# Retimed side work in the input-projection phase: Fourier groups, key and query rotation, first attention loads

A Trainium2 kernel in Tile, reviewed for correctness before it was run.

## The reference

~~~python
import jax, jax.numpy as jnp
from jax import lax
import numpy as np
D_MODEL = 2048
BATCH = 1
SEQ = 512
DEPTH = 1
DEC_BATCH = 1
DEC_SEQ = 256
PAST_LEN = 128
MIX_WIDTH = D_MODEL
F_WIDTH = MIX_WIDTH // 2
F_GROUPS = 8
F_CH = F_WIDTH // F_GROUPS
A_WIDTH = MIX_WIDTH - F_WIDTH
HEAD_DIM = 64
N_Q_HEADS = A_WIDTH // HEAD_DIM
N_KV_HEADS = 4
GQA_GROUP = N_Q_HEADS // N_KV_HEADS
KV_WIDTH = N_KV_HEADS * HEAD_DIM
IN_WIDTH = F_WIDTH + A_WIDTH + 2 * KV_WIDTH
WINDOW = 128
BLOCK = 128
ROPE_THETA = 10000.0
D_FF = 4 * D_MODEL
EPS = 1e-6
NEG_INF = -1e30
kernel_name = "hymba_fnet_swa_encoder"
def rmsnorm(x, g):
    xf = x.astype(jnp.float32)
    y = xf * lax.rsqrt(jnp.mean(xf * xf, axis=-1, keepdims=True) + EPS)
    return (y * g.astype(jnp.float32)).astype(x.dtype)
def rope_tables(seq_len):
    inv_freq = 1.0 / (ROPE_THETA ** (jnp.arange(0, HEAD_DIM, 2, dtype=jnp.float32) / HEAD_DIM))
    pos = jnp.arange(seq_len, dtype=jnp.float32)
    ang = pos[:, None] * inv_freq[None, :]
    ang = jnp.concatenate([ang, ang], axis=-1)
    return jnp.cos(ang), jnp.sin(ang)
def apply_rope(x, cos, sin):
    half = HEAD_DIM // 2
    x1, x2 = x[..., :half], x[..., half:]
    rot = jnp.concatenate([-x2, x1], axis=-1)
    c = cos[None, :, None, :].astype(x.dtype)
    s = sin[None, :, None, :].astype(x.dtype)
    return x * c + rot * s
def fourier_mix(zf, w_f):
    spec = jnp.fft.fft2(zf.astype(jnp.float32), axes=(1, 3), norm='ortho')
    re = spec.real.astype(zf.dtype)
    return jnp.einsum('bsgc,gcd->bsgd', re, w_f)
def window_attention(q, k, v, sink):
    B, S = q.shape[0], q.shape[1]
    nb = S // BLOCK
    qb = q.reshape(B, nb, BLOCK, N_KV_HEADS, GQA_GROUP, HEAD_DIM)
    pad = ((0, 0), (BLOCK, BLOCK), (0, 0), (0, 0))
    kp = jnp.pad(k, pad).reshape(B, nb + 2, BLOCK, N_KV_HEADS, HEAD_DIM)
    vp = jnp.pad(v, pad).reshape(B, nb + 2, BLOCK, N_KV_HEADS, HEAD_DIM)
    kb = jnp.concatenate([kp[:, :-2], kp[:, 1:-1], kp[:, 2:]], axis=2)
    vb = jnp.concatenate([vp[:, :-2], vp[:, 1:-1], vp[:, 2:]], axis=2)
    scale = HEAD_DIM ** -0.5
    s = jnp.einsum('bnqhgd,bnkhd->bnhgqk', qb, kb).astype(jnp.float32) * scale
    blk = jnp.arange(nb)[:, None] * BLOCK
    qpos = blk + jnp.arange(BLOCK)[None, :]
    kpos = blk - BLOCK + jnp.arange(3 * BLOCK)[None, :]
    valid = (jnp.abs(qpos[:, :, None] - kpos[:, None, :]) <= WINDOW) \
        & (kpos >= 0)[:, None, :] & (kpos < S)[:, None, :]
    s = jnp.where(valid[None, :, None, None, :, :], s, NEG_INF)
    sink_l = sink.astype(jnp.float32).reshape(N_KV_HEADS, GQA_GROUP)[None, None, :, :, None, None]
    m = jnp.maximum(jnp.max(s, axis=-1, keepdims=True), sink_l)
    p = jnp.exp(s - m)
    p = p / (jnp.sum(p, axis=-1, keepdims=True) + jnp.exp(sink_l - m))
    o = jnp.einsum('bnhgqk,bnkhd->bnqhgd', p.astype(v.dtype), vb)
    return o.reshape(B, S, N_Q_HEADS, HEAD_DIM)
def hybrid_layer(x, ln_mix_g, w_in, w_fourier, attn_sink, out_norm_fourier_g,
                 out_norm_attn_g, w_out, ln_mlp_g, w_up, w_down):
    B, S, _ = x.shape
    h = rmsnorm(x, ln_mix_g)
    z = h @ w_in
    o1 = F_WIDTH
    o2 = o1 + A_WIDTH
    o3 = o2 + KV_WIDTH
    zf = z[..., :o1].reshape(B, S, F_GROUPS, F_CH)
    q = z[..., o1:o2].reshape(B, S, N_Q_HEADS, HEAD_DIM)
    k = z[..., o2:o3].reshape(B, S, N_KV_HEADS, HEAD_DIM)
    v = z[..., o3:].reshape(B, S, N_KV_HEADS, HEAD_DIM)
    of = fourier_mix(zf, w_fourier).reshape(B, S, F_WIDTH)
    cos, sin = rope_tables(S)
    q = apply_rope(q, cos, sin)
    k = apply_rope(k, cos, sin)
    oa = window_attention(q, k, v, attn_sink).reshape(B, S, A_WIDTH)
    mixed = jnp.concatenate([rmsnorm(of, out_norm_fourier_g), rmsnorm(oa, out_norm_attn_g)], axis=-1)
    x = x + mixed @ w_out
    h = rmsnorm(x, ln_mlp_g)
    u = jax.nn.relu(h @ w_up)
    x = x + (u * u) @ w_down
    return x
def setup_inputs(seed: int = 0) -> dict:
    key = jax.random.key(seed)
    ks = jax.random.split(key, 16)
    f32 = jnp.float32
    nrm = lambda k, shape, s: jax.random.normal(k, shape, f32) * s
    return {
        'x_prompt': nrm(ks[0], (BATCH, SEQ, D_MODEL), 1.0),
        'x_sample': nrm(ks[1], (DEC_BATCH, DEC_SEQ, D_MODEL), 1.0),
        'ln_mix_g': 1.0 + nrm(ks[2], (DEPTH, D_MODEL), 0.02),
        'w_in': nrm(ks[3], (DEPTH, D_MODEL, IN_WIDTH), D_MODEL ** -0.5),
        'w_fourier': nrm(ks[4], (DEPTH, F_GROUPS, F_CH, F_CH), F_CH ** -0.5),
        'attn_sink': nrm(ks[5], (DEPTH, N_Q_HEADS), 0.5),
        'out_norm_fourier_g': 1.0 + nrm(ks[6], (DEPTH, F_WIDTH), 0.02),
        'out_norm_attn_g': 1.0 + nrm(ks[7], (DEPTH, A_WIDTH), 0.02),
        'w_out': nrm(ks[8], (DEPTH, MIX_WIDTH, D_MODEL), MIX_WIDTH ** -0.5),
        'ln_mlp_g': 1.0 + nrm(ks[9], (DEPTH, D_MODEL), 0.02),
        'w_up': nrm(ks[10], (DEPTH, D_MODEL, D_FF), D_MODEL ** -0.5),
        'w_down': nrm(ks[11], (DEPTH, D_FF, D_MODEL), D_FF ** -0.5),
        'ln_final_g': 1.0 + nrm(ks[12], (D_MODEL,), 0.02),
    }
def trunk(x, ln_mix_g, w_in, w_fourier, attn_sink, out_norm_fourier_g,
          out_norm_attn_g, w_out, ln_mlp_g, w_up, w_down, ln_final_g):
    for l in range(DEPTH):
        x = hybrid_layer(x, ln_mix_g[l], w_in[l], w_fourier[l], attn_sink[l],
                         out_norm_fourier_g[l], out_norm_attn_g[l], w_out[l],
                         ln_mlp_g[l], w_up[l], w_down[l])
    return rmsnorm(x, ln_final_g)
def reference(x_prompt, x_sample, ln_mix_g, w_in, w_fourier, attn_sink,
              out_norm_fourier_g, out_norm_attn_g, w_out, ln_mlp_g, w_up,
              w_down, ln_final_g):
    y_prompt = trunk(x_prompt, ln_mix_g, w_in, w_fourier, attn_sink, out_norm_fourier_g,
                     out_norm_attn_g, w_out, ln_mlp_g, w_up, w_down, ln_final_g)
    y_sample = trunk(x_sample, ln_mix_g, w_in, w_fourier, attn_sink, out_norm_fourier_g,
                     out_norm_attn_g, w_out, ln_mlp_g, w_up, w_down, ln_final_g)
    return (y_prompt, y_sample)
_drawn_inputs = setup_inputs
def setup_inputs(seed=0):
    import zlib
    import numpy as np
    out = dict(_drawn_inputs(seed))
    spreads = {}
    factors = {'attn_sink': 8.0,
     'out_norm_fourier_g': 5.141,
     'out_norm_attn_g': 5.351,
     'ln_mlp_g': 3.671,
     'ln_final_g': 2.914}
    for name, (base, spread) in spreads.items():
        noise = np.random.default_rng([zlib.crc32(name.encode()), seed]).standard_normal(out[name].shape)
        drawn = base * np.exp(spread * noise) if base else spread * noise
        out[name] = __import__('jax').numpy.asarray(drawn.astype(out[name].dtype))
    for name, factor in factors.items():
        out[name] = (out[name] * factor).astype(out[name].dtype)
    return out
~~~

## The kernel before

This version passed the check below.

Parts that the change does not touch are left out, as marked.

~~~python
import heapq
import math
from contextlib import ExitStack
import numpy as np
import concourse.bass as bass
import concourse.tile as tile
from concourse import mybir
from concourse._compat import with_exitstack
F32 = mybir.dt.float32
F32R = mybir.dt.float32r
BF16 = mybir.dt.bfloat16
AF = mybir.ActivationFunctionType
ALU = mybir.AluOpType
AX = mybir.AxisListType
PSUM = bass.MemoryType.PSUM
DRAM = bass.MemoryType.DRAM
P = 128
D = 2048
SEQ = 512
DSEQ = 256
T = SEQ + DSEQ
NM = T // P
NK = D // P
DFF = 8192
NFF = DFF // P
FG = 8
NH = 16
NKV = 4
HD = 64
IN_W = 2560
EPS = 1e-6
HALF = T // 2
NEG = -1e30
@with_exitstack
def hybrid_encoder(ctx: ExitStack, tc: tile.TileContext, a: dict):
# ... lines 36 to 39 left out
    cpool = ctx.enter_context(tc.tile_pool(name="cpool", bufs=1))
    wpool = ctx.enter_context(tc.tile_pool(name="wpool", bufs=1))
    dpool = ctx.enter_context(tc.tile_pool(name="dpool", bufs=1, space=DRAM))
    ident = cpool.tile([P, P], F32, tag="ident", name="ident")
    ones = cpool.tile([P, P], F32, tag="ones", name="ones")
    nc.vector.memset(ones[:], 1.0)
    mhalf = cpool.tile([P, 8], F32, tag="mhalf", name="mhalf")
    nc.vector.memset(mhalf[:], -0.5)
    def edge(pool):
        pool.tile([P, 56], F32, tag="edge", name="edge")
    def stat(name, w=NM):
        return cpool.tile([P, w], F32, tag=name, name=name)
# ... lines 52 to 60 left out
    def wload(src, na, nb, pool=wpool, bufs=2):
        raw = pool.tile([P, na, nb], F32, tag="raw", name="raw", bufs=bufs)
        nc.sync.dma_start(raw[:], src)
        return raw
    def wsplit(raw, g=None):
        hi = wpool.tile(raw.shape, F32R, tag="wh", name="wh", bufs=4)
        lo = wpool.tile(raw.shape, F32R, tag="wl", name="wl", bufs=4)
# ... lines 68 to 88 left out
    zf_d = [dpool.tile([P, T], F32, tag=f"zf{i}", name=f"zf{i}") for i in range(FG)]
    zk_d = [dpool.tile([P, T], F32, tag=f"zk{i}", name=f"zk{i}") for i in range(2)]
    zq_d = [dpool.tile([2 * P, T], F32, tag=f"zq{i}", name=f"zq{i}") for i in range(NKV)]
    qr_d = [[dpool.tile([2 * P, T], F32, tag=f"q{c}{i}", name=f"q{c}{i}") for c in "hl"] for i in range(NKV - 1)]
    of_d = dpool.tile([FG * P, T], F32, tag="of", name="ofd")
    oa_d = [dpool.tile([NH * HD, P], F32, tag=f"oa{i}", name=f"oad{i}") for i in range(NM)]
    y1_d = [[dpool.tile([P, 512], F32, tag=f"y1_{m}_{n}", name=f"y1_{m}_{n}") for n in range(4)] for m in range(NM)]
    x1_d = [[dpool.tile([P, 512], F32, tag=f"x1_{m}_{n}", name=f"x1_{m}_{n}") for n in range(4)] for m in range(NM)]
    w1_d = {x: [[dpool.tile([P, 4, 256], F32, tag=f"{x}{g}{e}", name=f"{x}{g}{e}") for e in range(2)] for g in range(2)] for x in ("s1", "s2")}
    b11_d = [dpool.tile([P, 8, HALF], F32, tag=f"b11{o}", name=f"b11{o}") for o in "hl"]
    s_d = [[dpool.tile([P, 2, HALF], F32, tag=f"s{i}_{j}", name=f"sd{i}_{j}") for j in range(NFF // 4)] for i in range(7)]
    gall = cpool.tile([P, 3 * NK], F32, tag="gall", name="gall")
# ... lines 101 to 106 left out
    def scale_rows(tmp_pool, ps, g, bufs=None):
        tmp = tmp_pool.tile([P, 4, P], F32, tag="tmp", name="tmp", bufs=bufs)
# ... lines 109 to 117 left out
    def out_load(i):
# ... lines 119 to 121 left out
        if 4 <= i < 20 and j >= 2:
            raws[i] = ap_.tile([P, FG, P], F32, tag="ofr", name="raw", bufs=2)[:].rearrange("p (a b) t -> p a (b t)", a=2)
# ... lines 124 to 137 left out
    def load_of(m, tiles=None):
        of_raw[m] = tiles or [
            op.tile([P, FG, P], F32, tag=f"of{'hl'[m - 1]}-1", name="ofr")
            if m < 3 else ap_.tile([P, FG, P], F32, tag="ofr", name="ofr", bufs=2)
# ... lines 142 to 147 left out
    vp = vctx.enter_context(tc.tile_pool(name="vp", bufs=1, side="right", reuse_waits="tile"))
    vhl = vp.tile([P, NM, NKV, 2, HD], F32R, tag="vhl", name="vhl")
    edge(vp)
    kctx = ExitStack()
    with ExitStack() as ph:
        hp = ph.enter_context(tc.tile_pool(name="hp", bufs=1, reuse_waits="tile"))
        pp = ph.enter_context(tc.tile_pool(name="pp1", bufs=6, space=PSUM))
        xr = [[hp.tile([P, 8, HALF], F32, tag=f"xr{k}{t}", name=f"xr{k}{t}") for t in range(2)] for k in range(2)]
        xs = [hp.tile([P, 2, 8, HALF], F32R, tag=f"xs{i}", name=f"xs{i}") for i in range(2)]
        rb = hp.tile([P, T], F32, tag="rb", name="rb")
# ... lines 158 to 163 left out
        def load7(n):
# ... lines 165 to 168 left out
            for i, x in enumerate(terms7.get(s, (s,))[:2]):
                if n < 2 or i > 0:
                    raw = wpool.tile([P, 4, 256], F32, tag="raw", name="raw", bufs=2)
                else:
                    raw = hq["p"].tile([P, 4, 256], F32, tag="wr", name="wr", bufs=5)
# ... lines 174 to 189 left out
        def high7(n):
# ... lines 191 to 193 left out
            wh = wpool.tile([P, 4, 256], F32R, tag="wh", name="wh", bufs=4)
            nc.scalar.activation(wh[:], x[:], AF.Copy)
            w7[n] = wh
        def low7(n):
# ... lines 198 to 200 left out
            wl = wpool.tile([P, 4, 256], F32R, tag="wl", name="wl", bufs=4)
            nc.vector.tensor_tensor(out=wl[:], in0=x[:], in1=f32(wh[:]), op=ALU.subtract)
            w7[n] = (wh, wl)
        def product7(n):
# ... lines 205 to 208 left out
            if e == 0 and opens:
                for r in range(2):
                    tag, bufs = ("f", 2) if bank == "Y" and g == 1 else ("ps", 6)
                    ps7[bank, g, r] = pp.tile([P, 512], F32, tag=tag, name="p7", bufs=bufs)
# ... lines 213 to 221 left out
        def out7(n):
# ... lines 223 to 228 left out
            for r in range(2):
# ... lines 230 to 233 left out
                else:
                    z = hq["p"].tile([P, HALF], F32, tag=f"z{c}{t}", name="z7", bufs=2 if how else 4)
# ... lines 236 to 252 left out
        def place(x, k, t):
            fx[x] = hp.tile([P, 8, HALF], F32R, tag=f"xr{k}{t}", name=f"xf{k}{t}")[:]
        def difference(e):
            fx["d"] = hq["p"].tile([P, 4, HALF], F32, tag="d7", name="d7")[:]
# ... lines 257 to 265 left out
        high_at, low_at = {}, {}
        def step(at, n, fn):
            at.setdefault(n, []).append(fn)
        for e in range(2):
            step(high_at, e, lambda e=e: xhigh(h1, b11, e))
# ... lines 271 to 290 left out
        with tc.tile_pool(name="xp", bufs=2, reuse_waits="tile") as xp:
            wv = [xp.tile([P, 4, 256], F32, tag="raw", name="raw", bufs=4) for _ in range(4)]
            places = xs[1][:].rearrange("p o k t -> p (o k t)").rearrange("p (r o i t) -> p r o i t", r=6, o=2, i=4)
            places = [places[:, i] for i in range(6)]
            places += [xp.tile([P, 2, 4, P], F32R, tag="vt", name="vt", bufs=2)[:] for _ in range(2)]
            xhl = {}
            def load_x(m):
                xt = xp.tile([P, D], F32, tag="xt", name=f"xt{m}", bufs=3)
# ... lines 299 to 308 left out
            def v_proj(m, between=None):
                pv = pp.tile([P, 512], F32, tag="ps", name="pv")
# ... lines 311 to 326 left out
            def row_scale(m):
                dg = xp.tile([P, P], F32, tag="dg", name="dg", bufs=1)
# ... lines 329 to 331 left out
                pb = pp.tile([P, 512], F32, tag="f", name="pb", bufs=2)
# ... lines 333 to 336 left out
            gt = xp.tile([2 * 32, P], F32, tag="gt", name="gt", bufs=1)
# ... lines 338 to 342 left out
            def gains(r, n, c0):
                pg = pp.tile([P, 512], F32, tag="f", name="pg", bufs=2)
# ... lines 345 to 354 left out
            def four(m):
                pts = [pp.tile([P, 512], F32, tag="ps", name="pt") for _ in range(4)]
# ... lines 357 to 386 left out
            def idle(n):
                pw = pp.tile([P, 512], F32, tag="f", name="pw", bufs=2)
# ... lines 389 to 430 left out
        with tc.tile_pool(name="hq", bufs=1, reuse_waits="tile") as hq["p"], tc.manual_schedule(
            engines={mybir.EngineType.SP, mybir.EngineType.Activation, mybir.EngineType.DVE}
        ):
# ... lines 434 to 436 left out
            for n in range(NP7):
                for fn in high_at.get(n, ()):
                    fn()
                sum7(n + 3)
                high7(n + 3)
                low7(n + 2)
                for fn in low_at.get(n, ()):
                    fn()
                product7(n)
                out7(n - 1)
# ... lines 447 to 450 left out
        zp = ph.enter_context(tc.tile_pool(name="zp", bufs=2, reuse_waits="tile"))
        fctx = ExitStack()
        fp = fctx.enter_context(tc.tile_pool(name="fp", bufs=1, reuse_waits="tile"))
        cc = fp.tile([P, 2, P], F32, tag="cc", name="cc")
        nc.sync.dma_start(cc[:], a["c_chan"])
        tabh = fp.tile([P, 4, 256], F32R, tag="tabh", name="tabh")
        tabl = fp.tile([P, 4, 256], F32R, tag="tabl", name="tabl")
        for i in range(2):
            tab = fp.tile([P, 2, 256], F32, tag="zf", name="tab", bufs=2)
            nc.sync.dma_start(tab[:], a["c_pos"][:, 2 * i : 2 * i + 2, :])
            split(tabh[:, 2 * i : 2 * i + 2, :], tabl[:, 2 * i : 2 * i + 2, :], tab[:])
        ssf = fp.tile([P, T], F32, tag="ssf", name="ssf")
        fst = {}
        def load_group(g):
            wf = fp.tile([P, P], F32, tag="wf", name="wf", bufs=2)
            nc.sync.dma_start(wf[:], a["w_fourier"][g])
            z = fp.tile([P, T], F32, tag="zf", name="zf", bufs=2)
            nc.sync.dma_start(z[:], zf_d[g][:])
            fst[g] = (z, wf)
        def fold(g):
            z, wf = fst.pop(g)
            nc.vector.tensor_tensor(out=z[:], in0=z[:], in1=rb[:], op=ALU.mult)
            pc = pp.tile([P, 512], F32, tag="f", name="pc", bufs=2)
            cw = fp.tile([P, 2, 2, P], F32R, tag="cw", name="cw", bufs=2)
# ... lines 475 to 477 left out
            e = fp.tile([P, 320], F32, tag="fe", name="fe")
            o = fp.tile([P, 256], F32, tag="fo", name="fo")
            s = fp.tile([P, 6, P], F32, tag="fs", name="fs")
# ... lines 481 to 495 left out
            sh = fp.tile([P, 6, P], F32R, tag="sh", name="sh")
            sl = fp.tile([P, 6, P], F32R, tag="sl", name="sl")
            split(sh[:], sl[:], s[:])
            ah = fp.tile([P, 6, P], F32R, tag="ah", name="ah")
            al = fp.tile([P, 6, P], F32R, tag="al", name="al")
            fst[g] = (sh, sl, cw, ah, al)
        def stage1(g, b):
            sh, sl, cw, ah, al = fst[g]
            pa = pp.tile([P, 512], F32, tag="f", name="pa", bufs=2)
            if b == 0:
# ... lines 506 to 509 left out
                t = fp.tile([P, 2, P], F32, tag="ft", name="ft")
# ... lines 511 to 517 left out
                    nc.tensor.matmul(
                        pa[:, q * 256 + ss[0] * P : q * 256 + ss[1] * P], l[:, 2 * b + q, :],
                        cw[:, o, ss[0] : ss[1], :], start=(n == 0), stop=(n == 2),
                    )
            off, step = (0, (128, 256), (0, 384))[b]
            v = pa[:, off : off + step + 128]
            v = bass.AP(v.tensor, v.offset, [v.ap[0], [step, 2], [1, P]])
            split(ah[:, 2 * b : 2 * b + 2, :], al[:, 2 * b : 2 * b + 2, :], v)
            if b == 1:
                split(ah[0:1, 2, :], al[0:1, 2, :], pa[0:1, 0:128])
            elif b == 2:
                split(ah[0:1, 5, :], al[0:1, 5, :], pa[0:1, 256:384])
        def stage2(g):
            ah, al = fst.pop(g)[3:]
            pe = pp.tile([P, 512], F32, tag="f", name="pe", bufs=2)
            pz = pp.tile([P, 512], F32, tag="f", name="pz2", bufs=2)
            for out, terms in ((pe[:, 0:256], ((0, 0), (2, 2))), (pe[:, 256:512], ((1, 1), (3, 3))), (pz[:, 0:256], ((4, 0), (5, 2)))):
                for t, (s, w) in enumerate(terms):
                    for n, (l, r) in enumerate(((ah, tabh), (ah, tabl), (al, tabh))):
                        nc.tensor.matmul(out, l[:, s, :], r[:, w, :], start=(t == 0 and n == 0), stop=(t == 1 and n == 2))
            of = fp.tile([P, T], F32, tag="of", name="of")
            nc.scalar.copy(
                of[:, 0:512].rearrange("p (s two) -> p two s", two=2), pe[:].rearrange("p (two s) -> p two s", two=2)
            )
            nc.vector.tensor_scalar(out=of[:, 512:768], in0=pz[:, 0:256], scalar1=math.sqrt(2.0), scalar2=None, op0=ALU.mult)
            if g == 0:
                nc.gpsimd.tensor_tensor(out=ssf[:], in0=of[:], in1=of[:], op=ALU.mult)
            else:
                sq = fp.tile([P, T], F32, tag="zf", name="sq", bufs=2)
                nc.gpsimd.tensor_tensor(out=sq[:], in0=of[:], in1=of[:], op=ALU.mult)
                nc.gpsimd.tensor_tensor(out=ssf[:], in0=ssf[:], in1=sq[:], op=ALU.add)
            nc.scalar.activation(of[:], of[:], AF.Copy, scale=gcat[:, g : g + 1])
            nc.scalar.dma_start(of_d[g * P : (g + 1) * P, :], of[:])
        def fourier_norm():
            ps_r = pp.tile([P, 512], F32, tag="f", name="ps_r", bufs=2)
            for m in range(NM):
                nc.tensor.matmul(ps_r[:, m : m + 1], ssf[:, m * P : (m + 1) * P], ones[:, 0:1], start=True, stop=True)
            rsqrt_of(r1[:], ps_r[:, :NM], FG * P, NM)
            fctx.close()
        kt = {}
        def open_attention():
            kp = kt["kp"] = kctx.enter_context(tc.tile_pool(name="kp", bufs=1, side="right", reuse_waits="tile"))
            for name, shape, src in (
                ("mask", [P, 384], a["c_mask"]), ("cosr", [P, T], a["c_cos"]), ("sinr", [P, T], a["c_sin"]),
                ("sink", [P, 64], a["attn_sink"].partition_broadcast(P)),
            ):
                kt[name] = kp.tile(shape, F32, tag=name, name=name)
                nc.sync.dma_start(kt[name][:, : src.shape[1]], src)
            kt["kdh"] = kp.tile([P, NKV, T], F32R, tag="kdh", name="kdh")
            kt["kdl"] = kp.tile([P, NKV, T], F32R, tag="kdl", name="kdl")
        def rotate(x, y, t0, engine=nc.gpsimd):
            shape = x.shape
            cb, sb = (
                kt[c][: shape[0], t0].rearrange("p (o t) -> p o t", o=1).to_broadcast(shape) for c in ("cosr", "sinr")
            )
            engine.tensor_tensor(out=y, in0=y, in1=sb, op=ALU.mult)
            nc.vector.tensor_tensor(out=x, in0=x, in1=cb, op=ALU.mult)
            nc.vector.tensor_tensor(out=x, in0=x, in1=y, op=ALU.add)
        def rows2(src, s):
            t0 = slice(s * HALF, (s + 1) * HALF)
            x, y = (kt["kp"].tile([P, 1, 512], F32, tag=c, name=c, bufs=n)[:, :, :HALF] for c, n in (("rx", 2), ("ry", 2)))
            z = src[:, t0].rearrange("p (o t) -> p o t", o=1)
            nc.sync.dma_start(x, z)
            for r in range(0, P, 64):
                nc.sync.dma_start(y[r : r + 32], z[r + 32 : r + 64])
                nc.sync.dma_start(y[r + 32 : r + 64], z[r : r + 32])
            rotate(x, y, t0)
            return x[:, 0, :], t0
        def keys(i, s):
            x, t0 = rows2(zk_d[i], s)
            kdh, kdl = kt["kdh"], kt["kdl"]
            for r in range(2):
                g, rs = 2 * i + r, slice(r * HD, (r + 1) * HD)
                for h in (slice(0, 64), slice(64, 128)):
                    nc.scalar.activation(kdh[h, g, t0], x[rs], AF.Copy)
                for h in (slice(0, 64), slice(64, 128)):
                    nc.vector.tensor_tensor(out=kdl[h, g, t0], in0=x[rs], in1=f32(kdh[rs, g, t0]), op=ALU.subtract)
        def queries(g, i, s):
            rs = slice(i * P, (i + 1) * P)
            x, t0 = rows2(zq_d[g][rs], s)
            hi = kt["kp"].tile([P, 512], F32R, tag="qs", name="rh", bufs=2)[:, :HALF]
            lo = kt["kp"].tile([P, HALF], F32, tag="rl", name="rl", bufs=2)
            split(hi, lo[:], x, HD ** -0.5)
            nc.scalar.dma_start(qr_d[g][0][rs, t0], f32(hi))
            nc.scalar.dma_start(qr_d[g][1][rs, t0], lo[:])
        units = [(b, g) for b in range(NM) for g in range(NKV)]
        state = {}
        def load_q(u):
            b, g = units[u]
            t0 = slice(b * P, (b + 1) * P)
            rows = lambda src: src[:, t0].rearrange("(h d) t -> d h t", d=HD)
            x = kt["kp"].tile([P, 4, P], F32, tag="rx", name="rx", bufs=2)
            state[u] = {"x": x}
            if g < NKV - 1:
                nc.sync.dma_start(x[0:64], rows(qr_d[g][0]))
                nc.sync.dma_start(x[64:128], rows(qr_d[g][1]))
                return
            y = kt["kp"].tile([P, 4, P], F32, tag="ry", name="ry", bufs=2)
            nc.sync.dma_start(x[0:64], rows(zq_d[g]))
            nc.sync.dma_start(y[0:32], rows(zq_d[g])[32:64])
            nc.sync.dma_start(y[32:64], rows(zq_d[g])[0:32])
            state[u]["y"] = y
        def rotate_q(u):
            b, g = units[u]
            if g == NKV - 1:
                rotate(state[u]["x"][:HD], state[u].pop("y")[:HD], slice(b * P, (b + 1) * P), nc.vector)
        def split_q(u):
            x = state[u].pop("x")
            qs = state[u]["qs"] = kt["kp"].tile([P, 4, P], F32R, tag="qs", name="qs", bufs=2)
            if units[u][1] < NKV - 1:
                nc.scalar.activation(qs[:], x[:], AF.Copy)
                return
            nc.scalar.activation(qs[0:64], x[0:64], AF.Copy, scale=HD ** -0.5)
            nc.vector.scalar_tensor_tensor(
                out=qs[64:128], in0=x[0:64], scalar=HD ** -0.5, in1=f32(qs[0:64]), op0=ALU.mult, op1=ALU.subtract
            )
        todo = {}
        def after(piece, fn):
            todo.setdefault(piece, []).append(fn)
        for g in range(FG):
            p0 = 1 + g
            after(p0 - 1, lambda g=g: load_group(g))
            after(p0, lambda g=g: fold(g))
            for b in range(3):
                after(p0 + 1 + b // 2 * 0.5, lambda g=g, b=b: stage1(g, b))
            after(p0 + 2, lambda g=g: stage2(g))
        after(10.5, fourier_norm)
        after(11, open_attention)
        jobs = [lambda i=i, s=s: keys(i, s) for i in range(2) for s in range(2)]
        jobs += [lambda g=g, i=i, s=s: queries(g, i, s) for g in range(NKV - 1) for i in range(2) for s in range(2)]
        for i, fn in enumerate(jobs):
            after(11 + i // 2 * 0.5 if i < 4 else 10 + 0.5 * i, fn)
        for u in range(2):
            after(18 + 0.5 * u, lambda u=u: (load_q(u), split_q(u)))
        after(18.5, lambda: load_of(0, [kt["kp"].tile([P, 4, P], F32, tag="ry", name="ofr", bufs=2) for _ in range(2)]))
        dst = [zk_d[i][:] for i in range(2)]
        dst += [zq_d[i // 2][(i % 2) * P : (i % 2 + 1) * P, :] for i in range(8)]
        cols = [2048, 1024, 1280, 1536, 1792]
        n_in = 4 * len(cols)
        in_raw, in_w = {}, {}
        def piece_load(p):
            if p < n_in:
                j, c0 = p % 4, cols[p // 4]
                in_raw[p] = wload(w_in[:, 4 * j : 4 * j + 4, c0 : c0 + 256], 4, 256)
            elif p < n_in + 2:
                out_load(p - n_in)
        def piece_split(p):
            if p < n_in:
                in_w[p] = wsplit(in_raw.pop(p))
                piece_load(p + 2)
            else:
                out_split(p - n_in, p - n_in < 2)
        with tc.manual_schedule(engines={mybir.EngineType.SP}):
            piece_load(0)
            piece_load(1)
        piece_split(0)
        last = ExitStack()
        for piece in range(n_in):
            pair, j = divmod(piece, 4)
            if piece == n_in - 4:
                last.enter_context(tc.manual_schedule(engines={mybir.EngineType.Activation, mybir.EngineType.DVE}))
            if j == 0:
                ps = [[pp.tile([P, 512], F32, tag="ps", name="pz") for _ in range(2)] for _ in range(2)]
            piece_split(piece + 1)
            wh, wl = in_w.pop(piece)
            for c in range(2):
                cs = slice(c * P, (c + 1) * P)
                for i in range(4):
                    first, stop = j == 0 and i == 0, j == 3 and i == 3
                    for w, o, n in ((wh, 0, 0), (wh, 1, 1), (wl, 0, 2)):
                        for s in range(2):
                            nc.tensor.matmul(
                                ps[c][s][:, :HALF], w[:, i, cs], whole[j // 2][s][o][:, 4 * (j % 2) + i, :],
                                start=first and n == 0, stop=stop and n == 2,
                            )
                if c == 0:
                    for fn in todo.pop(piece - 0.5, ()):
                        fn()
                    if piece == n_in - 1:
                        piece_split(piece + 2)
                if j == 3:
                    zs = zp.tile([P, T], F32, tag="zs", name="zs")
                    for s in range(2):
                        hs = slice(s * HALF, (s + 1) * HALF)
                        nc.vector.tensor_tensor(out=zs[:, hs], in0=ps[c][s][:, :HALF], in1=rb[:, hs], op=ALU.mult)
                    (nc.gpsimd if piece == n_in - 1 else nc.scalar).dma_start(dst[2 * pair + c], zs[:])
                    if piece == n_in - 1 and c == 0:
                        piece_split(piece + 3)
            for fn in todo.pop(piece, ()):
                fn()
        assert not todo
        last.close()
    out_ctx = ExitStack()
    op = out_ctx.enter_context(tc.tile_pool(name="op", bufs=1, reuse_waits="tile"))
    att = ExitStack()
    ap_ = att.enter_context(tc.tile_pool(name="att", bufs=2, reuse_waits="tile"))
    pp3 = att.enter_context(tc.tile_pool(name="pp3", bufs=1, space=PSUM, reuse_waits="tile"))
    mask, sink, kdh, kdl = (kt[c] for c in ("mask", "sink", "kdh", "kdl"))
    def key_blocks(b):
        lo, hi = (0, 3) if b < 4 else (4, 5)
        return max(lo, b - 1), min(hi, b + 1)
    def qk(u, heads):
        b, g = units[u]
        k0, k1 = key_blocks(b)
        nk = (k1 - k0 + 1) * P
        st = state[u]
        for h in heads:
            s = tiles.pop("s", None) or pp3.tile([P, 512], F32, tag="s", name="s", bufs=3)
            st[f"s{h}"] = s
            for n, kd in enumerate((kdl, kdh)):
                nc.tensor.matmul(s[:, :nk], st["qs"][:, h, :], kd[:, g, k0 * P : k0 * P + nk], start=(n == 0), stop=(n == 1))
    def row_max(u, heads):
        b, g = units[u]
        k0, k1 = key_blocks(b)
        nk = (k1 - k0 + 1) * P
        off = (k0 - b + 1) * P
        st = state[u]
        if heads[0] == 0:
            for x, w in (("mx", 4), ("nm", 4), ("rs", 4), ("es", 4), ("p", 4 * 384)):
                st[x] = ap_.tile([P, w], F32, tag=x, name=x)
            st["p"] = st["p"][:].rearrange("p (h k) -> p h k", h=4)
        mx = st["mx"]
        for h in heads:
            s = st[f"s{h}"]
            nc.vector.tensor_tensor_reduce(
                out=st["p"][:, h, :nk], in0=s[:, :nk], in1=mask[:, off : off + nk], scale=1.0,
                scalar=sink[:, 4 * g + h : 4 * g + h + 1], op0=ALU.add, op1=ALU.max, accum_out=mx[:, h : h + 1],
            )
        hs = slice(heads[0], heads[-1] + 1)
        nc.vector.tensor_scalar(out=st["nm"][:, hs], in0=mx[:, hs], scalar1=-1.0, scalar2=None, op0=ALU.mult)
        if heads[-1] == 3:
            nc.vector.tensor_tensor(out=st["es"][:], in0=sink[:, 4 * g : 4 * g + 4], in1=mx[:], op=ALU.subtract)
    def exps(u, heads):
        b, g = units[u]
        k0, k1 = key_blocks(b)
        nk = (k1 - k0 + 1) * P
        st = state[u]
        for h in heads:
            nc.scalar.activation(
                st["p"][:, h, :nk], st["p"][:, h, :nk], AF.Exp, bias=st["nm"][:, h : h + 1],
                accum_out=st["rs"][:, h : h + 1],
            )
        if heads[-1] == 3:
            nc.scalar.activation(st["es"][:], st["es"][:], AF.Exp)
    def normalize(u):
        k0, k1 = key_blocks(units[u][0])
        nk = (k1 - k0 + 1) * P
        st = state[u]
        rs, es, p = st["rs"], st["es"], st["p"]
        nc.vector.tensor_tensor(out=rs[:], in0=rs[:], in1=es[:], op=ALU.add)
        nc.vector.reciprocal(out=rs[:], in_=rs[:])
        for h in range(4):
            nc.gpsimd.tensor_scalar(
                out=p[:, h, :nk], in0=p[:, h, :nk], scalar1=rs[:, h : h + 1], scalar2=1.0, op0=ALU.mult, op1=ALU.mult
            )
        st["pt"] = {}
    def trans(u, kb):
# ... lines 775 to 778 left out
        pt = tiles.pop("t", None) or pp3.tile([P, 512], F32, tag="t", name="t", bufs=3)
        for h in range(4):
            nc.tensor.transpose(pt[:, h * P : (h + 1) * P], st["p"][:, h, kb * P : (kb + 1) * P], ident[:])
        th = ap_.tile([P, 512], F32R, tag="th", name="th", bufs=4)
        tl = ap_.tile([P, 512], F32R, tag="tl", name="tl", bufs=4)
# ... lines 784 to 786 left out
    def pv(u, kb):
# ... lines 788 to 792 left out
        if kb == 0:
            st["o"] = pp3.tile([P, 512], F32, tag="t", name="o", bufs=3)
# ... lines 795 to 802 left out
        if last:
            os = ap_.tile([HD, 4 * P], F32, tag="os", name="os", bufs=2)
# ... lines 805 to 818 left out
    def oa_tiles(m):
        oa[m] = [
            op.tile([P, 8, P], F32R, tag=f"of{c}{m - 1}", name=f"oa{c}{m}") for c in "hl"
        ] + [op.tile([P, P], F32, tag=f"sr{m}", name="sr")]
    def load_oa(m, when=lambda dt, fn: fn(), spare=None):
        oa_tiles(m)
        oh, ol, sr = oa[m]
        if spare is None:
            raws = [op.tile([P, 4, P], F32, tag="oar", name="oar", bufs=2)[:] for _ in range(2)]
# ... lines 828 to 847 left out
    events, clock = [], [0.0, 0]
    def at(t, fn):
        clock[1] += 1
        heapq.heappush(events, (t, clock[1], fn))
    def later(dt, fn):
        at(clock[0] + dt, fn)
    def run_events(t):
        while events and events[0][0] <= t:
            clock[0], _, fn = heapq.heappop(events)
            fn()
    for u in range(len(units)):
        t = pace * u + t_first
# ... lines 860 to 865 left out
        if u + 2 < len(units):
            at(t - 3, lambda u=u: load_q(u + 2))
            at(t - 3 + t_rot, lambda u=u: rotate_q(u + 2))
            at(t - 3 + t_split, lambda u=u: split_q(u + 2))
        for kb in range(3):
            at(t + t_trans + d_trans * kb, lambda u=u, kb=kb: trans(u, kb))
# ... lines 872 to 894 left out
    ofs = [[op.tile([P, FG, P], F32R, tag=f"of{c}{m}", name=f"of{c}{m}") for c in "hl"] for m in range(NM)]
# ... lines 896 to 906 left out
    with tc.manual_schedule(engines={mybir.EngineType.SP, mybir.EngineType.Activation, mybir.EngineType.DVE, mybir.EngineType.Pool}):
        tiles = {"s": pp3.tile([P, 512], F32, tag="s", name="s", bufs=3), "t": pp3.tile([P, 512], F32, tag="t", name="t", bufs=3)}
        run_events(-0.5)
        for n in range(4):
            for m in range(NM):
                ps = pp3.tile([P, 512], F32, tag="mm", name="pm", bufs=2)
# ... lines 913 to 917 left out
                xc = ap_.tile([P, 512], F32, tag="xc", name="xc", bufs=2)
# ... lines 919 to 925 left out
    tp = tctx.enter_context(tc.tile_pool(name="tp", bufs=1, side="right", reuse_waits="tile"))
    xf = tp.tile([P, 7, 2, 4, HALF], F32R, tag="xf", name="xf")
    edge(tp)
    xq_d = dpool.tile([P, 4, 4, HALF], F32, tag="xq", name="xq")
    x2_d = [dpool.tile([P, 2, 4, HALF], F32, tag=f"x2_{i}", name=f"x2_{i}") for i in range(7)]
    bctx = ExitStack()
    bp = bctx.enter_context(tc.tile_pool(name="bp", bufs=1, side="right", reuse_waits="tile"))
# ... lines 933 to 935 left out
    def x1_factors(pt, n, mp, when=lambda dt, fn: fn()):
        cx = bp.tile([P, 8, 2, P], F32, tag="cx", name="cx", bufs=2)
# ... lines 938 to 958 left out
    NG = DFF // 512
    steps = (("a11", 0, "X"), ("a12", 1, "Z"), ("s2", 5, "X"), ("s1", 3, "Y"), ("s3", 4, "X"), ("s4", 2, "Y"), ("a22", 6, "X"))
    first_of = {"X": 0, "Z": 1, "Y": 3}
    a21_d = [dpool.tile([P, 2, HALF], F32, tag=f"a21_{g}", name=f"a21_{g}") for g in range(NG)]
    p_d = [[dpool.tile([P, 2, HALF], F32, tag=f"p{q}_{g}", name=f"pd{q}_{g}") for g in range(NG)] for q in range(4)]
# ... lines 964 to 966 left out
    def up_load(u, name):
# ... lines 968 to 972 left out
        raw = pool.tile([P, 4, 256], F32, tag=tag, name="ur", bufs=bufs)
# ... lines 974 to 976 left out
    def up_sum(u, s):
        name = steps[s][0]
        op_ = lambda out, x, y, op: nc.vector.tensor_tensor(out=uw[u, out][:], in0=uw[u, x][:], in1=uw[u, y][:], op=op)
        if s == 1:
            uw[u, "s1"] = up.tile([P, 4, 256], F32, tag="sx", name="sx", bufs=2)
            op_("s1", "a21", "a22", ALU.add)
        elif s == 2:
            uw[u, "s2"] = up.tile([P, 4, 256], F32, tag="sx", name="sx", bufs=2)
# ... lines 985 to 991 left out
    def up_high(u, s):
        raw = uw[u, steps[s][0]]
        wh = wpool.tile([P, 4, 256], F32R, tag="wh", name="wh", bufs=4)
        nc.scalar.activation(wh[:], raw[:], AF.Copy)
        ux[u, s] = (raw, wh)
    def up_low(u, s):
        raw, wh = ux[u, s]
        wl = wpool.tile([P, 4, 256], F32R, tag="wl", name="wl", bufs=4)
        nc.vector.tensor_tensor(out=wl[:], in0=raw[:], in1=f32(wh[:]), op=ALU.subtract)
        ux[u, s] = (wh, wl)
    def up_product(u, s):
        kh, g = units[u]
        _, f, bank = steps[s]
        if s == first_of[bank]:
            ups[u, bank] = pp.tile([P, 2, 512], F32, tag="ps", name="pu")
# ... lines 1007 to 1018 left out
    def up_tile(u, q, load=False):
        o = uo[u, q] = up.tile([P, 2, HALF], F32, tag="o", name="o", bufs=8)
# ... lines 1021 to 1038 left out
    def up_left(u, i, x, y, op):
        sm = uo[u, {6: C22, 4: C11}[i]] if u == len(units) - 1 and i in (4, 6) else up.tile([P, 2, HALF], F32, tag="sm", name="sm", bufs=3)
# ... lines 1041 to 1065 left out
    def up_step(u, s):
# ... lines 1067 to 1087 left out
        if i in (0, 1):
            if (i, o) == (0, 0):
                right.append(up_ctx.enter_context(tc.tile_pool(name="xs", bufs=2, side="right", reuse_waits="tile")))
            if o == 0:
                right[1].append(right[2].tile([P, 2, 4, HALF], F32R, tag="xs", name="xs"))
# ... lines 1093 to 1100 left out
    def x2_load(i):
        for c in range(2):
            xq[i, c] = up.tile([P, 2, HALF], F32, tag="o", name="xq", bufs=8)
            nc.gpsimd.dma_start(xq[i, c][:], xq_d[:, 2 * c : 2 * c + 2, i, :])
    def x2_sums(i):
        ta, tb = (up.tile([P, 2, HALF], F32, tag="o", name="xt", bufs=8) for _ in range(2))
# ... lines 1107 to 1113 left out
    def x2_split(i):
        fs, src = xq[i].pop(0)
        hi, lo = (up.tile([P, 2, HALF], F32R, tag="sm", name="xhl", bufs=3) for _ in range(2))
# ... lines 1117 to 1128 left out
    with tc.tile_pool(name="pp4", bufs=1, space=PSUM, reuse_waits="tile") as pq, tc.manual_schedule(
        engines={mybir.EngineType.Activation, mybir.EngineType.DVE, mybir.EngineType.Pool, mybir.EngineType.SP}
    ):
        yps = {}
        def turn_loads(half):
            n, mp = divmod(half, 3)
            if half:
                yp = op.tile([P, 2, 512], F32, tag=f"of{'hl'[half % 2]}5", name="yp")[:]
# ... lines 1137 to 1140 left out
            for s, m in enumerate((mp, mp + 3)):
                nc.sync.dma_start(yp[:, s, :], y1_d[m][n][:])
                pool, tag, bufs = ((bp, "xr", 1), (op, "oar", 2))[s]
                xr = pool.tile([P, 4, P], F32, tag=tag, name="xr", bufs=bufs)
# ... lines 1145 to 1152 left out
        def row_factors(mp):
            pr = pq.tile([P, 512], F32, tag="pr", name="pr", bufs=2)
# ... lines 1155 to 1158 left out
        def x1_rows(n, mp, yp, outs):
# ... lines 1160 to 1170 left out
            def factors():
                pt = pq.tile([P, 2, 512], F32, tag="pt", name="ptx", bufs=1)
# ... lines 1173 to 1182 left out
        spare = bp.tile([P, 8, 2, P], F32, tag="cx", name="cx", bufs=2)
        turn_loads(0)
        load_oa(5, lambda dt, fn: later(u_oa + dt, fn), [spare[:, 2 * i : 2 * i + 2].rearrange("p a b t -> p (a b) t") for i in range(2)])
        turn_loads(1)
        for half in range(2, 12):
# ... lines 1188 to 1195 left out
        for n in range(4):
            pieces = out_w[1, n]
            for mp in range(3):
                outs = []
                half = 3 * n + mp
                pm = pq.tile([P, 2, 512], F32, tag="mm", name="pm", bufs=2)
# ... lines 1202 to 1208 left out
    pp = ctx.enter_context(tc.tile_pool(name="pp5", bufs=4, space=PSUM, reuse_waits="tile"))
    manual = ctx.enter_context(tc.manual_schedule(engines={mybir.EngineType.Activation, mybir.EngineType.DVE}))
    pts = [(pp.tile([P, 2, 512], F32, tag="ps", name="ptx"), n, mp) for n, mp, _ in pending]
# ... lines 1212 to 1217 left out
    up = up_ctx.enter_context(tc.tile_pool(name="up", bufs=1, reuse_waits="tile"))
# ... lines 1219 to 1236 left out
    def down_piece(k, q, h, keep=False):
        kk = k % HP
        apart = kk // 4 == (0 if (q, h) == (1, 1) else 1 if (q, h, keep) == (0, 0, True) else -1)
        if apart and kk % 4 < 2:
            raw = wpool.tile([P, 1024], F32, tag="raw", name="rw", bufs=2)
        elif apart:
            raw = ep["p"].tile([P, 1024], F32, tag="re", name="re", bufs=2)
        else:
            raw = ep["p"].tile([P, 1024], F32, tag="rd", name="rd", bufs=16)
# ... lines 1246 to 1263 left out
    def square(m, n):
        jk = ep["p"].tile([P, 512], F32, tag="jk", name="jk", bufs=1)
# ... lines 1266 to 1276 left out
    def last_rows(u, ps):
# ... lines 1278 to 1280 left out
        jk = ep["p"].tile([P, 512], F32, tag="jk", name="jk", bufs=1)
# ... lines 1282 to 1286 left out
        pq = pp.tile([P, 2, 512], F32, tag="ps", name="pdq")
# ... lines 1288 to 1336 left out
    def factor_tile(u, what):
        dt = F32R if what in ("sh", "sl") else F32
        if u == 0:
            return up.tile([P, 2, HALF], dt, tag="o", name="o" + what, bufs=8)
        return ep["p"].tile([P, 2, HALF], dt, tag=what, name=what, bufs=2 if what == "s2" else 3)
# ... lines 1342 to 1349 left out
    def sums(u):
# ... lines 1351 to 1355 left out
        for t, o in ws:
            if o is not None:
                add(t, o, ALU.subtract if i in (2, 3) else ALU.add)
            wh = wpool.tile([P, 1024], F32R, tag="wh", name="wh", bufs=4)
            wl = wpool.tile([P, 1024], F32R, tag="wl", name="wl", bufs=4)
# ... lines 1361 to 1389 left out
    HP = NFF // 4
    kept, parts, ep = {}, {}, {}
    dunits = [(kh, i, j) for kh in range(2) for i in order for j in range(HP // 2)]
    UL = len(units) - 1
# ... lines 1394 to 1407 left out
    ps = [pp.tile([P, 2, 512], F32, tag="ps", name="pd") for _ in range(3)]
# ... lines 1409 to 1417 left out
    epool = ep["p"] = ctx.enter_context(tc.tile_pool(name="ep", bufs=1, reuse_waits="tile"))
    hold = lambda tag, n, dt=F32: epool.tile([P, 2, HALF] if tag != "re" else [P, 1024], dt, tag=tag, name=tag, bufs=n)
    hold("re", 2)
    hold("sr", 3)
    epool.tile([P, 512], F32, tag="jk", name="jk")
    acc = [[None, None] for m in range(NM)]
    for i in range(2 * NM):
# ... lines 1425 to 1427 left out
        acc[i // 2][i % 2] = epool.tile([P, 1024], F32, tag=f"acc{i}", name=f"acc{i}")
    acc4 = lambda m, n: acc[m][n // 2][:, n % 2 * 512 : (n % 2 + 1) * 512]
    ep["gf"] = epool.tile([P, D], F32, tag="gf", name="gf")
# ... lines 1431 to 1434 left out
    for u, (kh, i, j) in enumerate(dunits):
        if j == 0 and u > 0:
            ps = [pp.tile([P, 2, 512], F32, tag="ps", name="pd") for _ in range(3)]
# ... lines 1438 to 1447 left out
        if u + 1 < len(dunits):
            lows(u + 1)
        for fn in beside[i][j] if kh == 1 and i in beside else ():
            fn()
        def evacuate(m, ns=None, i=i, ps=ps):
            for r, c, sign in results[i]:
# ... lines 1454 to 1521 left out
_INS = [
# ... lines 1523 to 1525 left out
_OUTS = {"y_prompt": (SEQ, D), "y_sample": (DSEQ, D)}
def kernel(**inputs):
# ... lines 1528 to 1536 left out
    for name, v in given.items():
        v = np.ascontiguousarray(v)
        arrays[f"in_{name}"] = v
        aps[name] = nc.dram_tensor(f"in_{name}", v.shape, mybir.dt.from_np(v.dtype), kind="ExternalInput").ap()
    for name, shape in _OUTS.items():
        aps[name] = nc.dram_tensor(f"out_{name}", shape, F32, kind="ExternalOutput").ap()
# ... lines 1543 to 1548 left out
~~~

## The change

The input projection runs as 20 weight pieces, and smaller jobs are hung on half-piece points through `after(...)`. The change packs the eight Fourier groups more tightly, so the Fourier norm ends at 8 instead of 10.5 and the attention pool opens at 8.5 instead of 11. Key and query rotations then start earlier and run one per half piece. This clears the last pieces for the first `load_q`/`split_q` pairs.

~~~diff
--- before.py
+++ after.py
@@ -634,22 +634,22 @@
         todo = {}
         def after(piece, fn):
             todo.setdefault(piece, []).append(fn)
         for g in range(FG):
-            p0 = 1 + g
+            p0 = (1, 2, 2.5, 3.5, 4, 5, 5.5, 6.5)[g]
             after(p0 - 1, lambda g=g: load_group(g))
             after(p0, lambda g=g: fold(g))
             for b in range(3):
-                after(p0 + 1 + b // 2 * 0.5, lambda g=g, b=b: stage1(g, b))
-            after(p0 + 2, lambda g=g: stage2(g))
-        after(10.5, fourier_norm)
-        after(11, open_attention)
+                after(p0 + 0.5, lambda g=g, b=b: stage1(g, b))
+            after(p0 + 1, lambda g=g: stage2(g))
+        after(8, fourier_norm)
+        after(8.5, open_attention)
         jobs = [lambda i=i, s=s: keys(i, s) for i in range(2) for s in range(2)]
         jobs += [lambda g=g, i=i, s=s: queries(g, i, s) for g in range(NKV - 1) for i in range(2) for s in range(2)]
         for i, fn in enumerate(jobs):
-            after(11 + i // 2 * 0.5 if i < 4 else 10 + 0.5 * i, fn)
+            after(8.5 + 0.5 * i if i < 8 else 12.5 + 0.5 * (i - 8), fn)
         for u in range(2):
-            after(18 + 0.5 * u, lambda u=u: (load_q(u), split_q(u)))
+            after(17 + u, lambda u=u: (load_q(u), split_q(u)))
         after(18.5, lambda: load_of(0, [kt["kp"].tile([P, 4, P], F32, tag="ry", name="ofr", bufs=2) for _ in range(2)]))
         dst = [zk_d[i][:] for i in range(2)]
         dst += [zq_d[i // 2][(i % 2) * P : (i % 2 + 1) * P, :] for i in range(8)]
         cols = [2048, 1024, 1280, 1536, 1792]
~~~

## The check

The check is the build for the chip, then a run in the instruction-level simulator with its race detector on. The run must end, and the outputs must be finite and agree with the reference within bounds. The ways it can end:

A. it passes
B. a data race: two accesses to the same memory (SBUF, PSUM or DRAM) that nothing orders, a PSUM bank conflict among them
C. a semaphore race: a wait that different increments can meet, or an increment or clear that is not ordered with a wait and can change what the wait sees
D. deadlock or hang: instructions wait on each other for ever, whether the build finds the cycle, the simulator stops, or the run times out
E. NaN or inf turns up in an output or on the way
F. wrong values: finite, but they differ from the reference by more than the check allows
G. a read of memory that was never written or still holds another tile's data, or an access out of bounds
H. the build refuses the kernel: no space, an operand or instruction that the hardware rules do not allow, or a check of the builder such as low-precision accumulation
I. the chip stops the program with an error

## The review, before the run

The change moves only entries of `todo`. The questions are whether each job still follows its producers in program order, and whether slots can still turn over. A key `n` runs at the end of piece `n`. A key `n - 0.5` runs inside piece `n`, at `c == 0`, before the `if j == 3:` block.

**Fourier groups, order.**
- Load is at 0, 1, 1.5, 2.5, 3, 4, 4.5, 5.5.
- Fold is at 1, 2, 2.5, 3.5, 4, 5, 5.5, 6.5.
- `stage1` follows fold by 0.5 and `stage2` by 1.
- Shared keys run in registration order, that is by `g`. At 2.5 the order is `stage1(1)`, `fold(2)`, `load_group(3)`; at 3 it is `stage2(1)`, `stage1(2)`, `load_group(4)`.
- The single `sh`/`sl` slots are rewritten after `stage1(g-1)`. The single `ah`/`al` slots are rewritten after `stage2(g-1)`. Safe.

**Tag `zf`, two slots.**
- At 3.5, `stage2(2)` wants `sq` while `z` of groups 3 and 4 hold both slots. `fold(3)`, which frees one, comes later in the code.
- `fold(3)` needs nothing from `sq`. It needs `sh` free (after `stage1(2)`) and a PSUM `f` slot, which the two `pe`/`pz` evacuations free.
- The old timetable already depended on such reordering: `fold(g+1)` preceded `stage1(g, 2)` with single-slot `sh`. The same pattern returns at 5. Probably safe.

**PSUM `f`.** Three `pa` tiles in a row pass through two slots. Each is evacuated within its own `stage1` call, so this costs a stall at most.

**Pools.** `fourier_norm` at 8 closes `fctx` after `stage2(7)` at 7.5. `open_attention` is registered before `jobs[0]` at 8.5. Every key is a multiple of 0.5 no greater than 18.5, so `assert not todo` holds.

**Keys.** `zk_d` is written in piece 3 and read at 8.5 to 10. Safe.

**Queries.** This is the least trustworthy place. `dst[2 * pair + c]` is written only when `j == 3`:
- `zq_d[0]` in piece 7
- `zq_d[1]` in piece 11
- `zq_d[2]` in piece 15
- `zq_d[3]` in piece 19

The jobs list has 4 key jobs, then 4 query jobs per group.
- Group 0 is jobs 4–7, at 10.5 to 12. Safe after piece 7.
- Group 1 is jobs 8–11, at 12.5 to 14. Safe after piece 11.
- Group 2 is jobs 12–15, at 14.5, 15, 15.5 and 16.

Job 12 is `queries(2, 0, 0)`, at 12.5 + 0.5·4 = 14.5. It runs in piece 15 at `c == 0`, through `todo.pop(piece - 0.5, ())`. Only after that does the same `c` iteration reach `(nc.gpsimd if piece == n_in - 1 else nc.scalar).dma_start(dst[2 * pair + c], zs[:])`, with `dst[6]` = `zq_d[2][0:128]`.

So `rows2(zq_d[2][0:128], 0)` issues five DMA reads of columns 0:384 before the tile's first write. Nothing else shown writes `zq_d[2]`. Dependency tracking follows program order, so it treats the later store as write-after-read and will not move it ahead of the read. The old formula put job 12 at 16, after both stores of piece 15.

Jobs 13 to 15 are legal, since 15 runs after both `c` iterations.

The bad bytes would pass through `rotate` and `split` into `qr_d[2]`, and from there into scores of query blocks 0–2 of group 2. The DRAM tile has no earlier content, so the most direct outcome is a complaint about reading unwritten memory. If the read gets through, NaN follows. A build refusal or a scheduler stall over the tile without a slot is also possible.

**Late loads.** `load_q(0)` at 17 and `load_q(1)` at 18 read `qr_d[0]` and `qr_d[1]`, complete after 12 and 14. Safe. The ACT/DVE manual schedule starts at piece 16 and sees job 15 and these loads in a workable order.

**Numerics.** No arithmetic changed.

A 4%, B 3%, C 1%, D 9%, E 20%, F 3%, G 53%, H 6%, I 1%.

Forecast: G.

## The result

The version produced NaN or inf.

~~~text
NonfiniteError: zq2_82 has 49152 nan elements, 100%
~~~

## The repair

A later version passed the same check. Against the failing version:

~~~diff
--- before.py
+++ after.py
@@ -640,21 +640,21 @@
             after(p0, lambda g=g: fold(g))
             for b in range(3):
                 after(p0 + 0.5, lambda g=g, b=b: stage1(g, b))
             after(p0 + 1, lambda g=g: stage2(g))
         after(8, fourier_norm)
         after(8.5, open_attention)
         jobs = [lambda i=i, s=s: keys(i, s) for i in range(2) for s in range(2)]
         jobs += [lambda g=g, i=i, s=s: queries(g, i, s) for g in range(NKV - 1) for i in range(2) for s in range(2)]
         for i, fn in enumerate(jobs):
-            after(8.5 + 0.5 * i if i < 8 else 12.5 + 0.5 * (i - 8), fn)
+            after(8.5 + 0.5 * i if i < 8 else 8.5 + 0.5 * i if i < 12 else 9.5 + 0.5 * i, fn)
         for u in range(2):
-            after(17 + u, lambda u=u: (load_q(u), split_q(u)))
+            after(17.5 + 0.5 * u, lambda u=u: (load_q(u), split_q(u)))
         after(18.5, lambda: load_of(0, [kt["kp"].tile([P, 4, P], F32, tag="ry", name="ofr", bufs=2) for _ in range(2)]))
         dst = [zk_d[i][:] for i in range(2)]
         dst += [zq_d[i // 2][(i % 2) * P : (i % 2 + 1) * P, :] for i in range(8)]
         cols = [2048, 1024, 1280, 1536, 1792]
         n_in = 4 * len(cols)
         in_raw, in_w = {}, {}
         def piece_load(p):
             if p < n_in:
                 j, c0 = p % 4, cols[p // 4]
~~~

## Why

**The fault.** One query job reads a quarter of a DRAM tile before the first store to that tile has been issued.

The line is `after(8.5 + 0.5 * i if i < 8 else 12.5 + 0.5 * (i - 8), fn)`. Jobs 0 to 3 are the key jobs, and jobs 4 to 15 are the query jobs, four for each `g`. Job 12 is therefore `queries(2, 0, 0)`, and its key is 12.5 + 0.5·4 = 14.5.

**Where its producer is.** `dst[2 * pair + c]` is stored only under `if j == 3:`, that is in pieces 3, 7, 11, 15 and 19. Piece 15 is `pair` 3. With two `zk_d` entries in front, `dst[6]` is `zq_d[2][0:128]` and `dst[7]` is `zq_d[2][128:256]`. Nothing else shown writes `zq_d[2]`.

**Order of events inside piece 15.** At `c == 0` the matmuls of that half are issued, then `for fn in todo.pop(piece - 0.5, ()):` runs key 14.5. The `if j == 3:` block with the `dma_start` to `dst[6]` comes after that, in the same trip of `c`. The read is thus earlier in code order than the write. Dependencies follow code order, so the later store is held as a write after a read, and nothing makes the read wait for data.

**The arithmetic of the message.** `rows2` calls `nc.sync.dma_start(x, z)` with `z` of 128 rows and `HALF` = 384 columns. That is 128·384 = 49152 elements, the number in `zq2_82 has 49152 nan elements, 100%`. The four `y` loads move 32·384 = 12288 elements each, and the whole tile holds 256·768 = 196608. The count therefore fits the `x` load of one query job. Jobs 13 to 15 sit at 15, 15.5 and 16, after both stores of piece 15, so only job 12 remains. The simulator fills unwritten memory with NaN, hence 100%.

**The repair.** The line that removes the fault is the new `after(...)` in the jobs loop.
- For `i < 12` it gives the same keys as before: 8.5 + 0.5·i equals 12.5 + 0.5·(i − 8).
- For `i >= 12` it gives 9.5 + 0.5·i, so job 12 moves from 14.5 to 15.5 and the last three move to 16, 16.5 and 17.

Key 15.5 runs inside piece 16, after both `zq_d[2]` stores. The read then depends on the store. This cures the fault and does not merely silence the check.

The other line, `after(17.5 + 0.5 * u, ...)`, has nothing to do with this message. It moves `load_q(0)` from 17 to 17.5 and leaves `load_q(1)` at 18. Those loads read `qr_d[0]` and `qr_d[1]`, which are complete after keys 12 and 14. The move keeps `load_q(0)` clear of job 15, which now sits at 17.

The Fourier times, `fourier_norm` at 8 and `open_attention` at 8.5 are the same in the version that passed, so they are not at fault.

**Not settled.** No run separates the two lines of the repair. By the code, moving job 12 alone to key 15 would be enough for this read (not run). Whether the failing version would have passed with only that change is not shown.

## On a chip

By the code this would also do harm on a chip: the load is ordered ahead of the store, so it would fetch whatever the DRAM tile held before. Those bytes would enter `qr_d[2]` and the scores of two heads of group 2 for query blocks 0 to 2, with wrong outputs as the likely result. This rests on the code alone; no run on a chip is shown, and what those bytes would be is not known.

## The review in hindsight

The review found the cause exactly. It placed job 12 at 14.5, mapped `dst[6]` to `zq_d[2][0:128]`, and saw that `todo.pop(piece - 0.5, ())` runs before the store in the same trip of `c`. It also noted that jobs 13 to 15 are legal.

It chose another letter, G at 53% against E at 20%. The step that went wrong is "the most direct outcome is a complaint about reading unwritten memory. If the read gets through, NaN follows." It assumed that an unwritten DRAM tile is reported as an unwritten read. Unwritten memory is filled with NaN. `zq_d[2]` is an `F32` DRAM tile that nothing had written at that point, which the review itself noted as "no earlier content". The first read of this tile here returns NaN, and the finite check meets it at the load.

Two smaller points. "Probably safe" for the `zf` slots left that suspicion open; the repaired version keeps the same Fourier times and passes. The phrase "scores of query blocks 0–2 of group 2" is too wide, since rows 0 to 127 hold only two of the group's four heads.

## What to carry to other kernels

When jobs hung on a timetable are moved earlier, list for each one the point where its input is stored and compare at the finest step, including where inside a trip the job is called relative to the store. Dependency tracking orders accesses as the code issues them, so a read issued before the first write gets no wait for that write. Check the first job of each group against the latest producer; here one job out of sixteen was half a piece too early. In this simulator such a read of a fresh `F32` DRAM tile shows up as NaN, and the element count in the message can be matched to one load.
